# A change to a kernel

A Trainium2 kernel in raw Bass for eight cores. Each change is traced through the code before it is run; then its result is given, and at the end why.

## The inputs

From the reference program:

~~~python
D_MODEL = 1024
BATCH = 8
SEQ = 2048
DEPTH = 1
DEC_BATCH = 128
DEC_SEQ = 8
PAST_LEN = 16384
PAGE_SIZE = 128
D_A = D_MODEL
D_B = D_MODEL
K_A = 3
K_B = 31
PLE_DIM = 256
EPS = 1e-6
LN_EPS = 1e-5
SPLITS = [D_A, 2 * D_A, 3 * D_A, 4 * D_A,
          4 * D_A + D_B, 4 * D_A + 2 * D_B, 4 * D_A + 3 * D_B,
          4 * D_A + 3 * D_B + D_MODEL]
D_IN = 4 * D_A + 3 * D_B + 2 * D_MODEL
kernel_name = "hybrid_shortconv_conformer_conv_decoder_step"
def setup_inputs(seed: int = 0) -> dict:
    key = jax.random.key(seed)
    ks = jax.random.split(key, 24)
    f32 = jnp.float32
    def nrm(k, shape, scale):
        return jax.random.normal(k, shape, f32) * scale
    return {
        "x_prompt": nrm(ks[0], (BATCH, SEQ, D_MODEL), 1.0),
        "x_sample": nrm(ks[1], (DEC_BATCH, DEC_SEQ, D_MODEL), 1.0),
        "state_conv_a": nrm(ks[2], (DEPTH, DEC_BATCH, K_A - 1, D_A), 1.0),
        "state_conv_b": nrm(ks[3], (DEPTH, DEC_BATCH, K_B - 1, D_B), 0.5),
        "p_prompt": nrm(ks[4], (DEPTH, BATCH, SEQ, PLE_DIM), 1.0),
        "p_sample": nrm(ks[5], (DEPTH, DEC_BATCH, DEC_SEQ, PLE_DIM), 1.0),
        "g_mix": 1.0 + nrm(ks[6], (DEPTH, D_MODEL), 0.02),
        "w_in": nrm(ks[7], (DEPTH, D_MODEL, D_IN), D_MODEL ** -0.5),
        "w_conv_a": nrm(ks[8], (DEPTH, K_A, D_A), K_A ** -0.5),
        "w_out_a": nrm(ks[9], (DEPTH, D_A, D_MODEL), D_A ** -0.5),
        "w_conv_b": nrm(ks[10], (DEPTH, K_B, D_B), K_B ** -0.5),
        "b_conv_b": nrm(ks[11], (DEPTH, D_B), 0.02),
        "ln_g": 1.0 + nrm(ks[12], (DEPTH, D_B), 0.02),
        "ln_b": nrm(ks[13], (DEPTH, D_B), 0.02),
        "w_out_b": nrm(ks[14], (DEPTH, D_B, D_MODEL), D_B ** -0.5),
        "w_o": nrm(ks[15], (DEPTH, D_MODEL, D_MODEL), D_MODEL ** -0.5),
        "w_pe": nrm(ks[16], (DEPTH, PLE_DIM, D_MODEL), PLE_DIM ** -0.5),
        "g_ple": 1.0 + nrm(ks[17], (DEPTH, D_MODEL), 0.02),
        "w_pg": nrm(ks[18], (DEPTH, D_MODEL, D_MODEL), D_MODEL ** -0.5),
        "g_final": 1.0 + nrm(ks[19], (D_MODEL,), 0.02),
    }
~~~

## The kernel

This version passes the check below. Parts that the changes do not touch are left out, as marked.

~~~python
import collections
import contextlib
import numpy as np
import concourse.bass as bass
import concourse.mybir as mybir
from concourse.bass_utils import run_bass_kernel_spmd
F32 = mybir.dt.float32
BF16 = mybir.dt.bfloat16
AF = mybir.ActivationFunctionType
ALU = mybir.AluOpType
D = 1024
NCH = 8
EPS = 1e-6
LN_EPS = 1e-5
NTOK = 2176
NP = 1024
NS = 128
TM = NP + NS
NPH = 16
NCOL = 64
W = 2 + NCOL
NRING = 12
NXS = 5
V_GMIX, V_GPLE, V_B2, V_LNG, V_LNB, V_WCA, V_WB = 0, 8, 16, 24, 32, 40, 64
NV = 128
BLOCKS = [
    dict(row0=0, t0=0, ns=0, nt=8, g0=0),
    dict(row0=1024, t0=1024, ns=NS, nt=9, g0=8),
]
def token_rows():
    rows = []
    for b in BLOCKS:
        for ph in range(NPH):
            rows += [b["t0"] + NPH * i + ph for i in range(NCOL)]
    rows += list(range(2048, NTOK))
    return np.array(rows)
def unit_order():
    units = []
    for b in range(len(BLOCKS)):
        o = [("bg", 0), ("bv", 0), ("bg", 1), ("bv", 1)]
        for j in range(NCH):
            o += [("ah", j), ("ac", j), ("az", j), ("ab", j)]
            if j + 2 < NCH:
                o += [("bg", j + 2), ("bv", j + 2)]
        o += [("ga", 0), ("zb", 0), ("zb", 1), ("oa", 0), ("ga", 1), ("oa", 1), ("zb", 2), ("ga", 2), ("oa", 2)]
        o += [("zb", j) for j in range(3, NCH)]
        for j in range(NCH):
            if j >= 3:
                o += [("ga", j), ("oa", j)]
            o += [("gb", j), ("ob", j)]
        units += [(b, kind, j) for kind, j in o]
    return units
UNITS = unit_order()
NU = len(UNITS) // len(BLOCKS)
UPOS = {u: t for t, u in enumerate(UNITS)}
WCOL = dict(bg=5, bv=4, ah=2, ac=1, az=3, ab=0, ga=7, zb=6, gb=8)
NSLOT = [3, 2]
NBANK = [2, 3]
def bank_of(b, kind, j):
    t = UPOS[b, kind, j] - b * NU
    return (t % NSLOT[b]) * NBANK[b]
HEAD_BANK = {("bg", 0): (2, 4), ("bv", 0): (3, 5), ("bg", 1): (0, 6), ("bv", 1): (1, 7)}
def unit_count(b, kind, j):
    return 8 * b + j + 1 + (2 if kind in ("bg", "bv") else 0)
CLOSING = [("gb", 0), ("gb", 1), ("gb", 2)] + [(k, j) for j in range(3, NCH) for k in ("ga", "gb")]
# ... lines 66 to 89 stand in the diff
    p = PAIRS[b].index((kind, t))
    same = [u for u in PAIRS[b][:p] if PAIR_AT[b][u] == PAIR_AT[b][kind, t]]
    return same[-1] if same else None
FIRST = [[0, 1], []]
NEXT = [[[t + 2] if t < 5 else [7, 8] if t == 5 else [] for t in range(8)], [[] for _ in range(9)]]
def x_order():
    o = []
    for b, blk in enumerate(BLOCKS):
        o += [("next", n) for n in FIRST[b]]
        o.append(("own", blk["g0"]))
        for t in range(blk["nt"]):
            if t + 1 < blk["nt"] and not (b == 0 and t == 6):
                o.append(("own", blk["g0"] + t + 1))
            if b == 0 and t == 5:
                o += [("next", 7), ("own", 7), ("next", 8)]
            else:
                o += [("next", n) for n in NEXT[b][t]]
    return o
XORDER = x_order()
XPOS = {u: i for i, u in enumerate(XORDER)}
NX0 = BLOCKS[0]["nt"] + BLOCKS[1]["nt"]
def turn_counts():
    n, out = [0, 0, 0], {}
    for b, blk in enumerate(BLOCKS):
        for t in range(2, blk["nt"]):
            n[t % 3] += 1
            out[b, t] = n[t % 3]
    return out
TURNS = turn_counts()
def stores_before(b, t):
    return t // 3 + ([3, 3, 2][t % 3] if b == 1 else 0)
XBF = {(b, t): 8 * b + t + 1 for b in range(2) for t in range(8)}
def square_order():
    o = [("h", t) for t in range(8)]
    for b, blk in enumerate(BLOCKS):
        g0, nt = blk["g0"], blk["nt"]
        o += [("n", n) for n in FIRST[b]]
        if b == 0:
            for t in range(5):
                o += [("a", t), ("n", t + 2)] + ([("b", t - 1)] if t > 0 else [])
            o += [("a", 5), ("n", 7), ("b", 4), ("n", 8), ("a", 6), ("a", 7), ("b", 5), ("b", 6), ("b", 7)]
            continue
        for t in range(nt):
            o.append(("a", g0 + t))
            if t > 0:
                o.append(("b", g0 + t - 1))
        o.append(("b", g0 + nt - 1))
    return o + [("b", 17)]
SQUARES = square_order()
SQPOS = {k: i for i, k in enumerate(SQUARES)}
COL_HEAD, COL_A, COL_B, COL_N = 0, 8, 25, 43
COUNTERS = (
    ["bg", "bv", "ah", "ac", "az", "ab", "ga", "oa", "zb", "gb", "ob"]
    + ["turned", "conv", "convs", "lnsum", "proj", "turn", "emb", "gate"]
# ... lines 144 to 162 left out
    def wait_ge(self, sem, value):
        if self.passed.get(sem.name, 0) < value:
            self.e.wait_ge(sem, value)
            self.passed[sem.name] = value
def build_program():
    nc = bass.Bass("TRN2", target_bir_lowering=False)
    def din(name, shape):
        return nc.dram_tensor(name, shape, F32, kind="ExternalInput").ap()
    def dout(name, shape):
        return nc.dram_tensor(name, shape, F32, kind="ExternalOutput").ap()
# ... lines 173 to 192 left out
    with contextlib.ExitStack() as st:
        def sb(name, shape, dt):
            return st.enter_context(nc.sbuf_tensor("t_" + name, shape, dt))
        class Region:
# ... lines 197 to 199 left out
            def at(self, lo, n, dt):
# ... lines 201 to 218 left out
        ring = [sb(f"ring{i}", [128, D], BF16) for i in range(NRING)]
        YA = Region("ya", NCH * TM * 2)
        yaT = YA.b.rearrange("p (k n) -> p k n", k=NCH)
        gfin = YA.at(0, D, F32)
        gmixb = YA.at(4096, D, F32)
        pT = YA.at(8192, 2 * TM, BF16).rearrange("p (q n) -> p q n", q=2)
        CB = Region("c", NCH * TM * 4)
        cbuf = CB.f.rearrange("p (k n) -> p k n", k=NCH)
        ybT = CB.at(0, NCH * TM, BF16).rearrange("p (k n) -> p k n", k=NCH)
        mT = CB.at(NCH * TM * 2, NCH * TM, BF16).rearrange("p (k n) -> p k n", k=NCH)
        ybuf = [CB.at(o, D, F32) for o in (0, 4096, 12288)]
        RB = NCOL * W * 2
        WR = Region("wr", 36864)
        wcv = [WR.at(4096 * i, 2 * D, BF16) for i in range(2)]
        RS = [WR.at(8192 + 2048 * i, D, BF16) for i in range(2)]
        tt = [WR.at(12288 + 32 * W * i, 16 * W, BF16).rearrange("p (r w) -> p r w", w=W) for i in range(2)]
        o = 12288 + 64 * W
        R = [WR.at(o + RB * i, RB // 2, BF16) for i in range(2)]
        Zs = WR.at(o + 2 * RB, 768, F32)
        wo_t = [WR.at(2048 * k, D, BF16) for k in range(NCH)]
        wpg_t = [WR.at(16384 + 2048 * k, D, BF16) for k in range(NCH)]
        wpe_t = [WR.at(32768 + 2048 * k, D, BF16) for k in range(2)]
        TA = Region("ta", 3 * TM * 4)
        tas = [TA.at(TM * 4 * i, TM, F32) for i in range(3)]
        u2T = [TA.at(2048 * i, D, BF16).rearrange("p (k t) -> p k t", k=NCH) for i in range(3)]
        junk = TA.at(6144, D, BF16)
        sprod = TA.at(8192, 8 * NS, F32)
        TP = Region("tmp", 6 * TM * 4)
        tmp = [TP.at(TM * 4 * i, TM, F32) for i in range(6)]
        t_gate, t_h, t_z, t_tap, t_Z, t_sq = tmp
        identf = t_Z[:, 0:128]
        Abuf = [TP.at(TM * 4 * i, D, F32) for i in range(3)]
        Bbuf = [TP.at(TM * 4 * (3 + i), D, F32) for i in range(3)]
        SX = 128 + NP + 32 + NS
        XV = Region("xv", 2 * SX * 4 + 3 * 2048)
        sext = [XV.at(SX * 4 * i, SX, F32) for i in range(2)]
        vt = [XV.at(2 * SX * 4 + 2048 * i, D, BF16) for i in range(2)]
        Zv = XV.at(2 * SX * 4 + 4096, D, BF16)
        xs = [XV.at(4096 * i, D, F32) for i in range(4)] + [CB.at(8192, D, F32)]
        AC = Region("acc", 2 * TM * 4)
        accs = AC.at(0, TM, F32)
        accq = AC.at(TM * 4, TM, F32)
        xb = [AC.at(2048 * i, D, BF16) for i in range(2)]
        xn = [AC.at(4096 + 2048 * i, D, BF16) for i in range(2)]
        xh = [AC.at(2048 * i, D, BF16) for i in range(4)]
        ps = st.enter_context(nc.psum_tensor("ps", [128, 8, 512], F32))
        psb = ps.bitcast(BF16)
        psf = ps.rearrange("p b n -> p (b n)")
# ... lines 267 to 271 left out
        pair_out = dict(A=s.hres, T=s.u2c, pe=s.emul, pg=s.gtanh)
# ... lines 273 to 275 left out
        s_wo = [s.wo0, s.wo1, s.wo2, s.wo3, s.wo4, s.wo5, s.wo6, s.wo7]
# ... lines 277 to 307 left out
        def tensor_program(e):
            pe = Engine(e)
            def mm(out, lhsT, rhs, start, stop, pos=None):
                if pos is None:
                    return e.matmul(out, lhsT=lhsT, rhs=rhs, start=start, stop=stop, skip_group_check=True)
                return e.matmul(out, lhsT=lhsT, rhs=rhs, start=start, stop=stop, tile_position=pos,
                                skip_group_check=True)
            def slot_free(t):
# ... lines 316 to 319 left out
                elif t - n >= NSLOT[b]:
                    ob, okind, oj = UNITS[t - NSLOT[b]]
                    pe.wait_ge(unit_out[okind], unit_count(ob, okind, oj))
                elif b == 1:
                    for kind, i in PAIRS[0][-5:]:
                        p = pair_of(0, kind, i)
                        if p < 6 and (p in (0, 2) if t == n else p in (2, 4)):
                            pe.wait_ge(pair_out[kind], i + 1)
            def weights(t):
                pe.wait_ge(s_w[t % NRING], 16 * (t // NRING + 1))
                return ring[t % NRING]
            def columns(b):
                return [(0, 512), (512, 1024)] + ([(1024, TM)] if BLOCKS[b]["ns"] else [])
            def from_u(b, kind, j):
# ... lines 334 to 336 left out
                for lo, hi in columns(b):
# ... lines 338 to 342 left out
                    for k in range(NCH):
                        i = mm(pf(b, kind, j, lo, hi), w[:, 128 * k:128 * k + 128], uT[:, k, lo:hi], k == 0, k == 7)
                i.then_inc(unit_done[kind], 1)
            def from_y(b, kind, j):
# ... lines 347 to 349 left out
                for k in range(NCH):
                    pe.wait_ge(s.ya if kind == "oa" else s.yb, 8 * b + k + 1)
                    src = yaT if kind == "oa" else ybT
                    for lo, hi in columns(b):
                        i = mm(pf(b, kind, j, lo, hi), w[:, 128 * k:128 * k + 128], src[:, k, lo:hi], k == 0, k == 7)
                i.then_inc(unit_done[kind], 1)
            def conv(b, j):
# ... lines 357 to 362 left out
                elif j > 0:
# ... lines 364 to 370 left out
                for r in range(16):
                    for q in range(4):
                        g = 16 * q + r
                        i = mm(psf[32 * q:32 * q + 32, 3072 + 64 * r:3072 + 64 * r + 64],
                               wcv[v][0:96, 32 * g:32 * g + 32], R[v][0:96, g * W:g * W + NCOL], True, True, (0, 32 * q))
                i.then_inc(s.conv, 1)
            def conv_s(j):
# ... lines 378 to 380 left out
                for r in range(16):
                    for q in range(4):
                        g = 16 * q + r
                        i = mm(psf[32 * q:32 * q + 32, 3072 + 32 * r:3072 + 32 * r + 32],
# ... lines 385 to 388 left out
            def head():
                pe.wait_ge(s.zero, 1)
                def fill(n):
                    for _ in range(n):
                        mm(ps[:, 1, :], Zv[:, 0:128], Zv[:, 0:512], True, True)
# ... lines 394 to 399 left out
                    for k in range(NCH):
                        i = e.transpose(out=psb[:, 6 + t % 2, 128 * k:128 * k + 128],
                                        in_=xh[t % 4][:, 128 * k:128 * k + 128], identity=idb[:])
                    i.then_inc(s.turned, 1)
                def part(u, lo, hi):
                    b_, kind, j = UNITS[u]
                    bank = HEAD_BANK[kind, j][lo // 512]
                    w = weights(u)
                    pe.wait_ge(s.ut, hi // 128)
                    for k in range(NCH):
                        i = mm(ps[:, bank, lo % 512:lo % 512 + hi - lo], w[:, 128 * k:128 * k + 128], uT[:, k, lo:hi],
                               k == 0, k == 7)
                    return i
                for t in range(5):
                    turn(t)
                    fill(6)
                turn(5)
                fill(2)
                part(0, 0, 512).then_inc(s.bg, 1)
                turn(6)
                part(1, 0, 512).then_inc(s.bv, 1)
                turn(7)
                part(0, 512, 768)
                part(1, 512, 768)
                part(0, 768, 1024).then_inc(s.bg, 1)
                part(1, 768, 1024).then_inc(s.bv, 1)
                part(2, 0, 512).then_inc(s.bg, 1)
                part(2, 512, 1024).then_inc(s.bg, 1)
                part(3, 0, 512).then_inc(s.bv, 1)
                part(3, 512, 1024).then_inc(s.bv, 1)
            def norm_sums(b):
                TQ = (NP + BLOCKS[b]["ns"]) // 4
                pe.wait_ge(s.csum, 8 * b + 8)
                pe.wait_ge(s.csumsq, 7 * b + 7)
                for q in range(4):
                    for bank, src in ((6, accs), (7, accq)):
                        i = mm(ps[32 * q:32 * q + 32, bank, 0:TQ], onesq[:], src[:, TQ * q:TQ * q + TQ], True, True,
                               (0, 32 * q))
                i.then_inc(s.lnsum, 1)
            def pair_free(b, kind, t):
                before = pair_before(b, kind, t)
                if before is not None:
                    okind, ot = before
                    if okind == "T":
                        pe.wait_ge(s.u2c, 2 * b + 2)
                    else:
                        pe.wait_ge(pair_out[okind], BLOCKS[b]["g0"] + ot + 1)
            def proj(b, t):
                pair_free(b, "A", t)
                p = pair_of(b, "A", t)
                for k in range(NCH):
                    pe.wait_ge(s.m, 8 * b + k + 1)
                    pe.wait_ge(s_wo[k], 16 * (b + 1))
                    for h in range(2):
# ... lines 454 to 459 stand in the diff
                pe.wait_ge(s.pt, 16 * (b + 1))
                for q in range(2):
                    pe.wait_ge(s_we[q], 16 * (b + 1))
                    for h in range(2):
                        i = mm(ps[:, p + h, :], pT[:, q, 128 * t:128 * t + 128], wpe_t[q][:, 512 * h:512 * h + 512],
                               q == 0, q == 1)
                i.then_inc(s.emb, 1)
            def gate(b, t):
                pair_free(b, "pg", t)
                p = pair_of(b, "pg", t)
                if t < 2:
                    pe.wait_ge(s.u2c, 2 * b + t + 1)
                else:
                    pe.wait_ge(s_u2d[t % 3], 16 * TURNS[b, t])
                closing = b == 1 and t == 8
                order = [(k, h) for h in range(2) for k in range(NCH)] if closing else \
                    [(k, h) for k in range(NCH) for h in range(2)]
                for k, h in order:
                    pe.wait_ge(s.wscaled, 8 * b + k + 1)
                    i = mm(ps[:, p + h, :], u2T[t % 3][:, k, :], wpg_t[k][:, 512 * h:512 * h + 512], k == 0, k == 7)
                    if closing and k == 7:
                        i.then_inc(s.gate, 1)
                if not closing:
                    i.then_inc(s.gate, 1)
            def turn_tile(b, t):
                pe.wait_ge(s.xbf, XBF[b, t])
                for k in range(NCH):
                    i = e.transpose(out=psb[:, pair_of(b, "T", 0) + t, 128 * k:128 * k + 128],
                                    in_=xb[t][:, 128 * k:128 * k + 128], identity=idb[:])
                i.then_inc(s.turn, 1)
            for b, blk in enumerate(BLOCKS):
                if b == 0:
                    head()
                else:
                    for j in range(2):
                        from_u(b, "bg", j)
                        from_u(b, "bv", j)
                for j in range(NCH):
                    from_u(b, "ah", j)
                    if b == 0 and j == 1:
                        conv(b, 0)
                    elif 1 < j < 7 or b == 1 and j > 0:
                        conv(b, j)
                    from_u(b, "ac", j)
                    if b == 1 and j == 7:
                        conv_s(7)
                    elif j == 7:
                        conv(b, 7)
                    from_u(b, "az", j)
                    if (b, j) in ((1, 0), (0, 1)):
                        conv(b, j)
                    elif b == 1 and j < 7:
                        conv_s(j)
                    from_u(b, "ab", j)
                    if j + 2 < NCH:
                        from_u(b, "bg", j + 2)
                        if b == 1 and j == 0:
                            conv_s(0)
                        from_u(b, "bv", j + 2)
                for kind, j in (u[1:] for u in UNITS[b * NU + 6 * NCH:(b + 1) * NU]):
                    if kind in ("oa", "ob"):
                        from_y(b, kind, j)
                    else:
                        from_u(b, kind, j)
# ... lines 524 to 544 stand in the diff
                ac.wait_ge(s.squared, SQPOS[kind, i])
                e.activation(out=dst[:, 0:n], in_=src, func=AF.Square, scale=0.0625 if kind == "a" else 0.03125,
                             accum_out=ssq[:, col:col + 1]).then_inc(s.squared, 1)
            def head_tanh(j, h):
                n = 2 * j + h + 1
                ac.wait_ge(s.bg, n)
                dst = t_gate if j == 0 else t_sq
                bank = HEAD_BANK["bg", j][h]
                e.activation(out=dst[:, 512 * h:512 * h + 512], in_=ps[:, bank, :], func=AF.Tanh,
                             scale=0.5).then_inc(s.e_bg, 1)
            def glu_tanh(b, j):
                c, T = 8 * b + j, NP + BLOCKS[b]["ns"]
                ac.wait_ge(s.bg, c + 3)
                if b == 1 and j == 0:
                    ac.wait_ge(s.eadd, 7)
                ac.wait_ge(s.e_bv, c + 2)
                e.activation(out=t_gate[:, 0:T], in_=pf(b, "bg", j, 0, T), func=AF.Tanh, scale=0.5).then_inc(s.e_bg, 1)
            def conv_halo(b, j):
                c, v = 8 * b + j, j % 2
                if b == 0:
                    ac.wait_ge(s.tt, c + 1)
                    e.copy(out=halo_t[:, j, :, :], in_=tt[v][:, :, 64:66]).then_inc(s.vkept, 1)
                else:
                    ac.wait_ge(s.vkept, j + 1)
                    if j >= 2:
                        ac.wait_ge(s_rr[v], 192 * (c // 2))
                    else:
                        ac.wait_ge(s.proj if j == 0 else s.gate, 8)
                    e.copy(out=tt[v][:, :, 0:2], in_=halo_t[:, j, :, :]).then_inc(s.vhalo, 1)
            def sample_history(j):
                v = j % 2
                ac.wait_ge(s_vh[v], 16 * (j // 2 + 1))
                e.activation(out=RS[v][0:96, :], in_=RS[v][0:96, :], func=AF.Copy, scale=2.0).then_inc(s.vhist, 1)
            def square_conv(b, j):
                c, T = 8 * b + j, NP + BLOCKS[b]["ns"]
                ac.wait_ge(s.t2, c + 1)
                if b == 1:
                    ac.wait_ge(s.csamp, j + 1)
                if j == 0:
                    dst = accq
                    if b == 0:
                        ac.wait_ge(s.ut, 8)
                    else:
                        ac.wait_ge(s.xnn, 9)
                        ac.wait_ge(s.und0, 16 * 5)
                        ac.wait_ge(s.und1, 16 * 4)
                else:
                    dst = t_sq
                    ac.wait_ge(s.csumsq, 7 * b + j - 1)
                    ac.wait_ge(s.e_bv, 4)
                    if b == 1:
                        ac.wait_ge(s.yout, 8)
                e.activation(out=dst[:, 0:T], in_=cbuf[:, j, 0:T], func=AF.Square, bias=vcol(V_B2, j)).then_inc(s.csq, 1)
            def short_in(b, j):
# ... lines 599 to 617 left out
            def short_shift(b, j):
                c, F = 8 * b + j, sext[j % 2]
                tail = F[:, 128 + 14 * 64:1152].rearrange("p (r n) -> p r n", r=2)
                ac.wait_ge(s.sext, c + 1)
                e.copy(out=F[:, 0:128].rearrange("p (r n) -> p r n", r=2)[:, :, 1:64],
                       in_=tail[:, :, 0:63]).then_inc(s.slast, 1)
                if b == 0:
                    ac.wait_ge(s.shalo, c + 1)
                    e.copy(out=halo_s[:, j, :].unsqueeze(2), in_=tail[:, :, 63:64]).then_inc(s.skept, 1)
                else:
                    e.copy(out=skeep[:, j, 0:2].unsqueeze(2), in_=tail[:, :, 63:64])
# ... lines 629 to 637 left out
            def merge_gate(b, kind, j):
# ... lines 639 to 646 left out
                else:
# ... lines 648 to 651 left out
                    elif p < 4:
# ... lines 653 to 658 left out
            def norm_gate(b, j):
# ... lines 660 to 663 left out
                elif j < 3:
# ... lines 665 to 676 left out
            def rows_bf16(b, t):
                g = BLOCKS[b]["g0"] + t
                ac.wait_ge(s.hres, g + 1)
                if t in (2, 3):
                    ac.wait_ge(s.turn, 2 * b + t - 1)
                elif t > 3:
                    ac.wait_ge(s_u2d[(t - 2) % 3], 16 * TURNS[b, t - 2])
                e.copy(out=xb[t % 2], in_=Abuf[t % 3]).then_inc(s.xbf, 1)
            def gate_tanh(b, t, h=None):
                g, p = BLOCKS[b]["g0"] + t, pair_of(b, "pg", t)
# ... lines 687 to 695 left out
            def next_squares(n, ahead=False):
                k, there = x_slot("next", n)
                ac.wait_ge(s_xs[k], there)
                square_rows("n", n, xs[k], COL_N + n, dst=xb[1] if ahead else junk)
# ... lines 700 to 715 left out
            for b, blk in enumerate(BLOCKS):
                nt, g0 = blk["nt"], blk["g0"]
                if b == 1:
                    glu_tanh(b, 0)
                    conv_halo(b, 0)
                    glu_tanh(b, 1)
                    conv_halo(b, 1)
                    sample_history(0)
                for j in range(NCH):
                    short_in(b, j)
                    if b == 0 and j < 2:
                        conv_halo(b, j)
                    elif b == 0 and j + 1 < NCH:
                        conv_halo(b, j)
                    if b == 0 and j == 1:
                        square_conv(b, 0)
                    if b == 0 and 1 < j < 7:
                        square_conv(b, j)
                    short_shift(b, j)
                    short_gate(b, j)
                    if b == 0 and j in (1, 7):
                        square_conv(b, j)
                    if b == 1 and j > 0:
                        square_conv(b, j)
                    if j + 2 < NCH:
                        glu_tanh(b, j + 2)
                        if b == 1:
                            if j == 0:
                                square_conv(b, 0)
                            conv_halo(b, j + 2)
                    if b == 1 and j + 1 < NCH:
                        sample_history(j + 1)
                    if b == 0 and j == 6:
                        conv_halo(b, 7)
                merge_gate(b, "ga", 0)
                norm_gate(b, 0)
                norm_gate(b, 1)
                merge_gate(b, "ga", 1)
                norm_silu(b, 0)
                norm_gate(b, 2)
                norm_silu(b, 1)
                merge_gate(b, "ga", 2)
                norm_silu(b, 2)
                for j in range(3, NCH):
                    norm_gate(b, j)
                    norm_silu(b, j)
                for j in range(NCH):
                    if j >= 3:
                        merge_gate(b, "ga", j)
                    merge_gate(b, "gb", j)
                    if j >= 4:
                        scale_gate_rows(b, 2 * j - 8)
                        scale_gate_rows(b, 2 * j - 7)
                for n in FIRST[b]:
                    next_squares(n, True)
                def row_squares(t):
                    ac.wait_ge(s.eadd, g0 + t + 1)
                    square_rows("b", g0 + t, Bbuf[t % 3], COL_B + g0 + t)
# ... lines 774 to 788 stand in the diff
                    next_squares(7)
                    rows_bf16(b, 6)
                    row_squares(4)
                    next_squares(8)
                    rows_bf16(b, 7)
                    gate_tanh(b, 5)
                    own_squares(6)
                    own_squares(7)
                    gate_tanh(b, 6)
                    row_squares(5)
                    gate_tanh(b, 7)
                    row_squares(6)
                    row_squares(7)
                    continue
                for t in range(nt):
                    if t > 0:
                        gate_tanh(b, t - 1)
# ... lines 806 to 812 stand in the diff
                        gate_tanh(b, t, 1)
                    if t > 0:
                        row_squares(t - 1)
                t = nt - 1
                if b == 1:
                    row_root(g0 + t - 1)
                    for h in range(2):
                        ac.wait_ge(s.eadd, g0 + nt + h)
                        square_rows("b", g0 + t + h, Bbuf[t % 3][:, 512 * h:512 * h + 512], COL_B + g0 + t + h, 512)
                    row_root(g0 + t)
                    ac.wait_ge(s.yout, g0 + nt + 1)
                    e.dma_start(out=y_d[NTOK - 128:NTOK, 512:1024], in_=ybuf[t % 3][:, 512:1024]).then_inc(s.yh1, 16)
        def vector_program(e):
            dv = Engine(e)
            def head_value(j, h):
                n = 2 * j + h + 1
                dv.wait_ge(s.bv, n)
                dv.wait_ge(s.e_bg, n)
                src = t_gate if j == 0 else t_sq
                lo, hi = 512 * h, 512 * h + 512
                e.scalar_tensor_tensor(out=vt[j][:, lo:hi], in0=src[:, lo:hi], scalar=1.0,
                                       in1=ps[:, HEAD_BANK["bv", j][h], :], op0=ALU.add, op1=ALU.mult).then_inc(s.e_bv, 1)
            def glu_value(b, j):
                c, v, T = 8 * b + j, j % 2, NP + BLOCKS[b]["ns"]
                dv.wait_ge(s.e_bg, c + 3)
                dv.wait_ge(s.bv, c + 3)
                dv.wait_ge(s.zv, c - 1)
                if b == 1 and j < 2:
                    dv.wait_ge(s.hres, 8)
                    dv.wait_ge(s.xnn, 9)
                val = pf(b, "bv", j, 0, T)
                i = e.scalar_tensor_tensor(out=vt[v][:, :], in0=t_gate[:, 0:NP], scalar=1.0, in1=val[:, 0:NP],
                                           op0=ALU.add, op1=ALU.mult)
                if b == 1:
                    if j >= 2:
                        dv.wait_ge(s.vks, j - 1)
                        dv.wait_ge(s.stap, 8 * (j - 1))
                    e.scalar_tensor_tensor(
                        out=vkeep[v][:, 0:32].rearrange("p (h c) -> p h c", c=2),
                        in0=phases(t_gate[:, 0:NP])[:, :, 62:64], scalar=1.0, in1=phases(val[:, 0:NP])[:, :, 62:64],
                        op0=ALU.add, op1=ALU.mult)
                    i = e.scalar_tensor_tensor(out=vkeep[v][:, 32:160], in0=t_gate[:, NP:T], scalar=1.0,
                                               in1=val[:, NP:T], op0=ALU.add, op1=ALU.mult)
                i.then_inc(s.e_bv, 1)
            def by_phases(b, j):
                c, v = 8 * b + j, j % 2
                dv.wait_ge(s.e_bv, 2 * c + 2 if c < 2 else c + 3)
                if c > 0:
                    dv.wait_ge(s.tt, c)
                vin = vt[v].rearrange("p (h b n) -> p b h n", h=NPH, b=2)
                zout = Zv.rearrange("p (b r h c) -> p b h r c", b=2, r=16, h=NPH)
                for n in range(2):
                    i = e.transpose(out=zout[:, n], in_=vin[:, n])
                i.then_inc(s.zv, 1)
# ... lines 867 to 871 left out
                if b == 1 and j < 2:
                    dv.wait_ge(s.proj if j == 0 else s.gate, 8)
# ... lines 874 to 893 left out
            def taps(b, j, ks):
# ... lines 895 to 898 left out
                for k in ks:
# ... lines 900 to 903 left out
                    elif c > 0:
# ... lines 905 to 931 left out
            def conv_turn(b, j):
                c = 8 * b + j
                dv.wait_ge(s.t1, c + 1)
                if b == 1:
                    dv.wait_ge(s.proj, 8)
# ... lines 937 to 973 left out
            def norm_factors(b):
# ... lines 975 to 981 left out
                e.transpose(out=sums, in_=ps[:, 6, 0:TQ])
                e.transpose(out=sqs, in_=ps[:, 7, 0:TQ]).then_inc(s.lnv, 1)
# ... lines 984 to 999 left out
            def merged(b, kind, j):
# ... lines 1001 to 1017 left out
                e.tensor_tensor(out=mT[:, j, 0:T], in0=tas[j % 3][:, 0:T], in1=g[:, 0:T],
# ... lines 1019 to 1035 left out
            def last_rows_bf16():
                g, p = 16, pair_of(1, "A", 8)
                k, there = x_slot("own", g)
                dv.wait_ge(s.proj, g + 1)
                dv.wait_ge(s_xs[k], there)
                dv.wait_ge(s_u2d[6 % 3], 16 * TURNS[1, 6])
                e.scalar_tensor_tensor(out=halves(xb[0]), in0=ps[:, p:p + 2, :], scalar=0.5, in1=halves(xs[k]),
                                       op0=ALU.mult, op1=ALU.add).then_inc(s.xlast, 1)
            def tile_turned(b, t):
                dv.wait_ge(s.turn, 2 * b + t + 1)
                e.tensor_copy(out=u2T[t], in_=psb[:, pair_of(b, "T", 0) + t, :].rearrange("p (k t) -> p k t", t=128)
                              ).then_inc(s.u2c, 1)
            def residual(b, t):
                g, p = BLOCKS[b]["g0"] + t, pair_of(b, "A", t)
                k, there = x_slot("own", g)
                dv.wait_ge(s.proj, g + 1)
                dv.wait_ge(s_xs[k], there)
                if t >= 3:
                    dv.wait_ge(s.xbf, g - 2)
                    dv.wait_ge(s.squared, SQPOS["a", g - 3] + 1)
                    dv.wait_ge(s.eadd, g - 2)
                e.scalar_tensor_tensor(out=halves(Abuf[t % 3]), in0=ps[:, p:p + 2, :], scalar=0.5, in1=halves(xs[k]),
                                       op0=ALU.mult, op1=ALU.add).then_inc(s.hres, 1)
            def gated(b, t, h=None):
                g, p = BLOCKS[b]["g0"] + t, pair_of(b, "pe", t)
                B = Bbuf[t % 3]
# ... lines 1062 to 1067 left out
            def embedded(b, t, h=None):
                g = BLOCKS[b]["g0"] + t
                A, B = Abuf[t % 3], Bbuf[t % 3]
                lo, hi = (0, D) if h is None else (512 * h, 512 * h + 512)
                dv.wait_ge(s.emul, g + 1 + (h or 0))
                e.scalar_tensor_tensor(out=B[:, lo:hi], in0=B[:, lo:hi], scalar=0.5, in1=A[:, lo:hi], op0=ALU.mult,
# ... lines 1074 to 1090 left out
            def next_rows(n):
                k, there = x_slot("next", n)
                dv.wait_ge(s.nrs, n + 1)
                dv.wait_ge(s.gmix, 16)
                dv.wait_ge(s_xs[k], there)
                if n >= 2:
                    dv.wait_ge(s_und[n % 2], 16 * (n // 2))
                else:
                    dv.wait_ge(s.nadd, 8)
                e.scalar_tensor_tensor(out=xn[n % 2], in0=xs[k], scalar=rsd[:, COL_N + n:COL_N + n + 1], in1=gmixb,
                                       op0=ALU.mult, op1=ALU.mult).then_inc(s.xnn, 1)
# ... lines 1102 to 1139 left out
            for b, blk in enumerate(BLOCKS):
                nt, g0 = blk["nt"], blk["g0"]
# ... lines 1142 to 1144 left out
                        by_phases(b, j)
                for j in range(NCH):
                    if b == 1 and j > 0 or 1 < j < 7:
                        conv_out(b, j)
                        conv_turn(b, j)
                    elif j == 1:
                        conv_out(b, 0)
                        conv_turn(b, 0)
                    short_in(b, j)
                    if b == 0 and j == 7:
                        conv_out(b, j)
                        conv_turn(b, j)
                    if b == 1 and j == 7:
                        sample_conv_out(7)
                    taps(b, j, [0, 1])
                    if b == 1 and j == 7:
                        norm_sums(b, 7)
                    if b == 0 and j > 0:
                        norm_sums(b, j - (j == 1))
                    if (b, j) in ((1, 0), (0, 1)):
                        conv_out(b, j)
                        conv_turn(b, j)
                    elif b == 1 and j < 7:
                        sample_conv_out(j)
                    taps(b, j, [2])
                    short_gate(b, j)
                    short_out(b, j)
                    if b == 0 and j == 1:
                        norm_sums(b, 1)
                    if b == 1 and j == 0:
                        sample_conv_out(0)
                        norm_sums(b, 0)
                    if b == 1 and 0 < j < 7:
                        norm_sums(b, j)
                    if j + 2 < NCH:
                        glu_value(b, j + 2)
                        by_phases(b, j + 2)
                norm_factors(b)
                merged(b, "oa", 0)
                norm(b, 0)
                norm(b, 1)
                if b == 1:
                    merged(b, "oa", 1)
                norm_out(b, 0)
                if b == 0:
                    merged(b, "oa", 1)
                norm(b, 2)
                norm_out(b, 1)
                merged(b, "oa", 2)
                for j in range(2, NCH):
                    if j + 1 < NCH:
                        norm(b, j + 1)
                    norm_out(b, j)
                for j in range(NCH):
# ... lines 1199 to 1217 stand in the diff
                    gated(b, 4)
                    residual(b, 6)
                    embedded(b, 4)
                    next_rows(7)
                    residual(b, 7)
                    out_rows(b, 4)
                    next_rows(8)
                    gated(b, 5)
                    embedded(b, 5)
                    gated(b, 6)
                    embedded(b, 6)
                    out_rows(b, 5)
                    gated(b, 7)
                    embedded(b, 7)
                    out_rows(b, 6)
                    out_rows(b, 7)
# ... lines 1234 to 1242 stand in the diff
                        residual(b, t + 1)
                    out_rows(b, t - 1)
                gated(b, nt - 2)
                embedded(b, nt - 2)
                t = nt - 1
                if b == 1:
                    for h in range(2):
                        gated(b, t, h)
                        embedded(b, t, h)
                    row_reciprocal(g0 + t - 1)
                    out_rows(b, t - 1)
                    c0 = COL_B + g0 + t
                    dv.wait_ge(s.squared, SQPOS["b", g0 + nt] + 1)
                    e.tensor_tensor(out=ssq[:, c0:c0 + 1], in0=ssq[:, c0:c0 + 1], in1=ssq[:, c0 + 1:c0 + 2],
                                    op=ALU.add).then_inc(s.zero, 1)
                    row_reciprocal(g0 + t)
                    out_rows(b, t, 0)
                    out_rows(b, t, 1)
        def gpsimd_program(e):
            po = Engine(e)
            def weight(t):
                if t >= len(UNITS):
                    return
                if t >= NRING:
                    b, kind, j = UNITS[t - NRING]
                    po.wait_ge(unit_done[kind], unit_count(b, kind, j))
                e.dma_start(out=ring[t % NRING][:, :], in_=w_src(t)).then_inc(s_w[t % NRING], 16)
            made = [0]
            def inv_root(kind, i, col, out_sem):
                po.wait_ge(s.squared, SQPOS[kind, i] + 1)
                e.tensor_scalar(out=ssq[:, col:col + 1], in0=ssq[:, col:col + 1],
                                scalar1=4.0 * EPS if kind == "a" else EPS, scalar2=None,
                                op0=ALU.add).then_inc(s.msq, 1)
                made[0] += 1
                po.wait_ge(s.msq, made[0])
                e.tensor_tensor(out=rsd[:, col:col + 1], in0=ssq[:, col:col + 1], in1=mhalf[:, 0:1],
                                op=ALU.pow).then_inc(out_sem, 1)
            def conv_weight(b, j):
                c, v = 8 * b + j, j % 2
                if j >= 2:
                    po.wait_ge(s.conv, c - 1)
                    if b == 1:
                        po.wait_ge(s.convs, j - 1)
                elif b == 1:
                    po.wait_ge(s.proj, 8)
                e.dma_start(out=wcv[v][0:96, :], in_=w_cv[j, :, :]).then_inc(s_cw[v], 16)
            def sample_history(j):
                v = j % 2
                if j >= 2:
                    po.wait_ge(s.convs, j - 1)
                else:
                    po.wait_ge(s.proj, 8)
                e.dma_start(out=RS[v][0:96, :], in_=sb_d[j, :, :]).then_inc(s_vh[v], 16)
            def sample_taps(j):
# ... lines 1297 to 1321 left out
            def resident(b, n):
# ... lines 1323 to 1328 left out
                if n < 8:
                    e.dma_start(out=wo_t[n], in_=w_o[128 * n:128 * n + 128, :]).then_inc(s_wo[n], 16)
                elif n < 16:
# ... lines 1332 to 1348 left out
            for b, blk in enumerate(BLOCKS):
                nt, g0, n0 = blk["nt"], blk["g0"], b * NU
# ... lines 1351 to 1376 left out
                for n in FIRST[b]:
# ... lines 1378 to 1395 left out
                for t in range(nt):
                    inv_root("a", g0 + t, COL_A + g0 + t, s.ars)
                    if 0 < t and t + 1 < nt:
                        inv_root("b", g0 + t - 1, COL_B + g0 + t - 1, s.brs)
        def sync_program(e):
# ... lines 1401 to 1421 left out
            def shifted(b, j):
# ... lines 1423 to 1430 left out
                elif b == 1:
# ... lines 1432 to 1455 left out
            for b, blk in enumerate(BLOCKS):
                nt, g0 = blk["nt"], blk["g0"]
# ... lines 1458 to 1491 left out
                for n in FIRST[b]:
# ... lines 1493 to 1500 left out
                for t in range(nt):
                    if t + 1 < nt:
# ... lines 1503 to 1515 left out
                sp.wait_ge(s.yout, g0 + nt)
                if b == 0:
                    e.dma_start(out=y_d[rows(b, nt - 1), :], in_=ybuf[(nt - 1) % 3]).then_inc(s_yd[(nt - 1) % 3], 16)
                else:
                    e.dma_start(out=y_d[NTOK - 128:NTOK, 0:512], in_=ybuf[(nt - 1) % 3][:, 0:512]).then_inc(s.yh0, 16)
# ... lines 1521 to 1616 left out
~~~

## The check

Each version is built for the chip and then run in the instruction-level simulator with its race detector on. The run must end, and the outputs must be finite and agree with the reference within bounds. A version can fail by a data race, a semaphore race, a deadlock, NaN or inf, wrong values, a read of memory that it has not written, or a refusal by the build. The simulator fills memory that was never written with NaN and refuses most reads of bytes that still belong to an earlier tile. The race detector takes semaphore waits and drains, with what follows from them, as order. Queue order serves between TensorE's matmuls and transposes, except in the row-tile case below; on another engine it does not order a compute instruction's write after an earlier compute instruction's read, whatever the distance. It also counts as data races, when nothing orders them, two engines on one PSUM bank and 32-partition quadrant, reads included; two matmuls from different row tiles of one tiling mode into one bank and quadrant; and two Pool instructions in which different Q7 cores both read or both write the same 16 partitions, the cores being counted from each operand's start partition. A wait on an engine's compute instruction covers its earlier compute instructions. Most reads of SBUF or PSUM bytes last written under another tensor's name are refused, padding included.

## Change 1, to the kernel above

~~~diff
--- before.py
+++ after.py
@@ -66,24 +66,22 @@
 def closing_tmp(kind, j):
     return CLOSING.index((kind, j)) % 4
 def pair_order(nt, ahead):
-    o = [("A", 0), ("A", 1), ("T", 0)]
+    o = [("A", 0), ("A", 1), ("A", 2), ("T", 0)]
     for t in range(nt):
         o += [("pe", t)]
         if ahead and t + 3 == nt:
             o += [("A", nt - 1)]
         o += [("pg", t)]
-        if t + 2 < nt and not (ahead and t + 3 == nt):
+        if 0 < t and t + 2 < nt and not (ahead and t + 3 == nt):
             o += [("A", t + 2)]
     return o
 PAIRS = [pair_order(8, True), pair_order(9, False)]
-def pair_table(order, last):
-    ring = [6, 0, 4, 2]
-    cut = len(order) - len(last)
+def pair_table(order, ring, tail):
+    cut = len(order) - len(tail)
     at = {u: ring[i % 4] for i, u in enumerate(order[:cut])}
-    for u, i in zip(order[cut:], last):
-        at[u] = ring[(cut + i) % 4]
+    at.update(zip(order[cut:], tail))
     return at
-PAIR_AT = [pair_table(PAIRS[0], (0, 1, 3, 0, 2)), pair_table(PAIRS[1], ())]
+PAIR_AT = [pair_table(PAIRS[0], (6, 4, 0, 2), (0, 4, 2, 6, 0, 2, 6, 4)), pair_table(PAIRS[1], (6, 0, 4, 2), ())]
 def pair_of(b, kind, t):
     return PAIR_AT[b][kind, t]
 def pair_before(b, kind, t):
@@ -454,6 +452,18 @@
                         i = mm(ps[:, p + h, :], mT[:, k, 128 * t:128 * t + 128], wo_t[k][:, 512 * h:512 * h + 512],
                                k == 0, k == 7)
                 i.then_inc(s.proj, 1)
+            def first_proj(b):
+                for ks in (range(NCH - 1), (NCH - 1,)):
+                    for t in range(2):
+                        p = pair_of(b, "A", t)
+                        for k in ks:
+                            pe.wait_ge(s.m, 8 * b + k + 1)
+                            pe.wait_ge(s_wo[k], 16 * (b + 1))
+                            for h in range(2):
+                                i = mm(ps[:, p + h, :], mT[:, k, 128 * t:128 * t + 128],
+                                       wo_t[k][:, 512 * h:512 * h + 512], k == 0, k == 7)
+                        if k == 7:
+                            i.then_inc(s.proj, 1)
             def embed(b, t):
                 pair_free(b, "pe", t)
                 p = pair_of(b, "pe", t)
@@ -524,21 +534,20 @@
                     if kind == "ga" and j == 0:
                         norm_sums(b)
                 pe.wait_ge(s.lnv, 6 * (b + 1))
-                proj(b, 0)
                 pe.wait_ge(s.e_oa, 8 * b + 8)
                 pe.wait_ge(s.e_gb, 8 * b + 8)
-                proj(b, 1)
+                first_proj(b)
                 pe.wait_ge(s.e_ob, 8 * b + 8)
+                proj(b, 2)
                 turn_tile(b, 0)
-                for kind, t in PAIRS[b][3:]:
+                turn_tile(b, 1)
+                for kind, t in PAIRS[b][4:]:
                     if kind == "A":
                         proj(b, t)
                     elif kind == "pe":
                         embed(b, t)
                     else:
                         gate(b, t)
-                        if t == 0:
-                            turn_tile(b, 1)
         def scalar_program(e):
             ac = Engine(e)
             def square_rows(kind, i, src, col, n=D, dst=junk):
@@ -774,15 +783,17 @@
                 def own_squares(t):
                     square_rows("a", g0 + t, Abuf[t % 3], COL_A + g0 + t)
                 rows_bf16(b, 0)
+                rows_bf16(b, 1)
                 if b == 0:
                     own_squares(0)
-                    rows_bf16(b, 1)
                     next_squares(2)
+                    rows_bf16(b, 2)
                     for t in range(1, 5):
                         gate_tanh(b, t - 1)
                         own_squares(t)
                         next_squares(t + 2)
-                        rows_bf16(b, t + 1)
+                        if t > 1:
+                            rows_bf16(b, t + 1)
                         row_squares(t - 1)
                     gate_tanh(b, 4)
                     own_squares(5)
@@ -806,7 +817,9 @@
                     if t + 1 == nt:
                         ac.wait_ge(s.hres, g0 + nt)
                     own_squares(t)
-                    if t + 2 < nt:
+                    if t == 0:
+                        rows_bf16(b, 2)
+                    elif 1 < t and t + 2 < nt:
                         rows_bf16(b, t + 1)
                     if t + 1 == nt:
                         gate_tanh(b, t, 0)
@@ -1199,19 +1212,19 @@
                     if j >= 3:
                         merged(b, "oa", j)
                     merged(b, "ob", j)
-                for n in FIRST[b][:1]:
+                for n in FIRST[b]:
                     next_rows(n)
                 residual(b, 0)
-                for n in FIRST[b][1:]:
-                    next_rows(n)
+                residual(b, 1)
                 tile_turned(b, 0)
-                residual(b, 1)
                 tile_turned(b, 1)
+                residual(b, 2)
                 if b == 0:
                     next_rows(2)
                     for t in range(1, 5):
                         gated(b, t - 1)
-                        residual(b, t + 1)
+                        if t > 1:
+                            residual(b, t + 1)
                         embedded(b, t - 1)
                         next_rows(t + 2)
                         out_rows(b, t - 1)
@@ -1234,9 +1247,9 @@
                     continue
                 for t in range(1, nt - 1):
                     gated(b, t - 1)
-                    if t + 2 < nt:
+                    if 1 < t and t + 2 < nt:
                         residual(b, t + 1)
-                    else:
+                    elif t > 1:
                         last_rows_bf16()
                     embedded(b, t - 1)
                     if t + 2 == nt:
~~~

### Trace

1. The diff, hunk by hunk.
 - `pair_order`, `pair_table`, `PAIR_AT`: A2 moves ahead of T0. Block 0 gets ring (6,4,0,2) and an eight-entry tail. Touches PSUM pairs.
 - `first_proj`: new. A0 and A1 run k=0..6, then k=7. Touches `s.m`, `s_wo`, `s.proj`.
 - PE tail: `first_proj`, e_ob wait, `proj(b,2)`, both turns, then `PAIRS[b][4:]`.
 - ACT: `rows_bf16` 1 and 2 earlier, in both blocks (xb, `s.xbf`).
 - Vector: `next_rows` of FIRST both before `residual(0)`; residuals 1 and 2 earlier; the b=1 loop conditions follow.

2. Block 0 table, 25 units, cut 17. A0:6 A1:4 A2:0 T0:2 pe0:6 pg0:4 pe1:0 pg1:2 A3:6 pe2:4 pg2:0 A4:2 pe3:6 pg3:4 A5:0 pe4:2 pg4:6, then tail A6:0 pe5:4 A7:2 pg5:6 pe6:0 pg6:2 pe7:6 pg7:4. Block 1, ring (6,0,4,2), 28 units: A0:6 A1:0 A2:4 T0:2 pe0:6 pg0:0 pe1:4 pg1:2 A3:6 ... A8:2 pe7:6 pg7:0 pe8:4 pg8:2. Every unit has one pair, and A3..A8 come once each (t=1..6).

3. Can `first_proj` write banks whose last unit is still being read? NU is 88. Block 0 has three slots of two banks: gb7 is unit 86, 86%3=2, banks 4,5; ob7 is 87, slot 0, banks 0,1; oa7 is 85, banks 2,3. The first pass does not wait for m=8, so ob7 may still be unread; it touches pairs 6 and 4 only. Pair 6 is freed by `pe.wait_ge(s.lnv, 6 * (b + 1))`, pair 4 by `pe.wait_ge(s.e_gb, 8 * b + 8)`. Block 1 has two slots of three banks: gb7 in 0-2, ob7 in 3-5. A1 in pair 0 is behind e_gb. A2 (pair 0 in block 0, pair 4 in block 1) follows the e_ob wait. T0 in banks 2,3 follows e_oa, e_gb and e_ob in both blocks. Closed; the differing rings are exactly what the two layouts need.

4. Do the interleaved groups damage one another? A0 and A1 lie in different banks. The Trainium skill's PSUM page says a first matmul clears written-bits only in the bank it writes, so A0's partial sum survives A1's start and k=7 adds to it. `if k == 7` is false after the first pass (k is 6) and true after the second, so `s.proj` rises once for t=0, then once for t=1.

5. `turn_tile` has no `pair_free`. T0 is first in pair 2 in both blocks, and step 3 frees it. The next user, pg1, meets `okind == "T"` and waits u2c 2b+2, which covers both copies.

6. Does the block 0 order deadlock on PE, ACT and Vector? PE: first_proj, A2, turn 0 (xbf 1), turn 1 (xbf 2), pe0 (hres 1), pg0 (hres 2, u2c 1), pe1 (hres 3), pg1 (u2c 2), A3 (emul 1). Vector: residual 0, 1, copies 0, 1, residual 2 (proj 3), next_rows 2, then t=1: gated 0, embedded 0; t=2: gated 1, residual 3 (proj 4, eadd 1). ACT: rows 0, 1, squares, rows 2 (hres 3, turn 1), gate_tanh 0. Each wait points backwards.
 Middle: A4 waits gtanh 2, A5 gtanh 3, residual 5 in trip 4 follows gated 3. Tail: A6 waits hres 6; pe5 gtanh 4; A7 emul 5, which gated 4 gives before `residual(b, 7)`; pg5 gtanh 5; pe6 hres 7; pg6 hres 8; pe7 gtanh 6; pg7 emul 6. No cycle.

7. Block 1 loops. Vector t=2..6 gives residuals 3..7, and t=7 `last_rows_bf16`, as `elif t > 1` excludes t=1. ACT: t=0 gives rows 2, t=2..6 rows 3..7. PE: A8 waits gtanh of pg5; pg8 in pair 2 waits hres 17, incremented after `last_rows_bf16` on the same engine, so both readers of A8 are covered.

8. Is xb safe with `rows_bf16(b, 1)` moved? In block 0, `next_squares(n, True)` writes xb[1] on ACT, and the removed distance held `own_squares(0)`, whose squared wait ordered that write. The copy now waits only hres 2. But both `next_rows` now precede `residual(b, 0)`, and `next_rows(1)` waits `s.nrs` 2. `inv_root` starts with `po.wait_ge(s.squared, SQPOS[kind, i] + 1)`; the call site that feeds nrs is left out. Given that, hres 1 already implies the xb[1] squares are complete. Closed by the moved `next_rows`. Rows 2 into xb[0] waits turn 2b+1; rows 3 into xb[1] waits turn 2b+2.

9. Does `next_rows(1)` before `residual(0)` need anything later? It waits nrs 2, gmix, its x slot and nadd 8. `next 1` is position 1 in XORDER, before own 0, and its squares precede every row copy. No cycle. xn[1] lies over accq, whose PE readers precede lnv and so nadd.

10. Abuf[2] is tmp[2], written earlier by residual 2. Earlier gate readers on Vector come before m=8, which proj 3 implies; the same chain covers u2T[2], over tas. Residual 3 into Abuf[0] still waits xbf, squared and eadd. The SQUARES order a0, n2, a1, n3, b0 still matches the ACT program.

11. Does the input of residual 2 arrive? XORDER: n0 n1 o0 o1 n2 o2. By position in a ring of five, o2 reuses n0's slot, free after `next_rows(0)`. Residual 2 now precedes `next_rows(2)`, where before it followed. If SP waited for xnn 3 (the n2 transpose) in trip 0 before loading own 2 in trip 1, the two would block each other. The body of that SP loop and `x_slot` are left out; printed lines show only the `if t + 1 < nt:` head. This remains open and is not counted as a fault.

12. Block boundary: `PAIRS[0][-5:]` is pg5, pe6, pg6, pe7, pg7 at 6,0,2,6,4. The old table gave ring[(20+0,1,3,0,2)%4] = 6,0,2,6,4, the same. `slot_free` therefore meets the true last users of pairs 0, 2 and 4, and pair 6 still ends with pe7.

13. Weighing: banks, groups, counts and printed wait chains all close. The riskiest new access is the early copy into xb[1], closed by `next_rows(1)` before `residual(0)` through nrs and squared. The remaining doubt is a hang through the unprinted SP order of step 11. The forecast is a pass.

Verdict before the run: it passes the check (chance of passing: 66 in 100).

### Result

The version passed the check. It also gave the right result on a Trainium2 chip.

## Why change 1 passed

A near version failed with a data race:

~~~text
PsumBankConflict: PSUM bank conflict (core 0): DVE READ(ps) and the earlier PE WRITE(ps) both use PSUM bank 0, partitions 0-31, and nothing orders them: the earlier instruction is PE instruction #2085 and engine DVE is only synchronized with PE instructions through #2066.
Prior Instruction I-2382 :  PE Matmult out=[dt.float32@ps_set:[[4096, 128], [1, 512]]] in=[dt.bfloat16@t_wr_set+2048:[[18432, 128], [1, 512]], dt.bfloat16@t_c_set+11648:[[18432, 128], [1, 128]]] start_tensor_calc=False stop_tensor_calc=False tile_size=(128, 128) tile_position=(0, 0) 
[cut]
~~~

From that version to this one:

~~~diff
--- before.py
+++ after.py
@@ -77,12 +77,10 @@
     return o
 PAIRS = [pair_order(8, True), pair_order(9, False)]
-def pair_table(order, last):
-    ring = [6, 0, 4, 2]
-    cut = len(order) - len(last)
+def pair_table(order, ring, tail):
+    cut = len(order) - len(tail)
     at = {u: ring[i % 4] for i, u in enumerate(order[:cut])}
-    for u, i in zip(order[cut:], last):
-        at[u] = ring[(cut + i) % 4]
+    at.update(zip(order[cut:], tail))
     return at
-PAIR_AT = [pair_table(PAIRS[0], (0, 1, 3, 0, 2)), pair_table(PAIRS[1], ())]
+PAIR_AT = [pair_table(PAIRS[0], (6, 4, 0, 2), (0, 4, 2, 6, 0, 2, 6, 4)), pair_table(PAIRS[1], (6, 0, 4, 2), ())]
 def pair_of(b, kind, t):
     return PAIR_AT[b][kind, t]
~~~

The weakest place is `first_proj(b)`, which runs k=0..6 of A0 and A1 with `s.m` only up to 8b+7 and before `pe.wait_ge(s.e_ob, 8 * b + 8)`. In block 0, ob7 is unit 87, and 87 % 3 = 0 puts it in banks 0 and 1, still to be read. The line that keeps A1 out of them is `PAIR_AT = [pair_table(PAIRS[0], (6, 4, 0, 2), ...`: A1 takes pair 4, where gb7 (86 % 3 = 2) was, freed by the `s.e_gb` wait. A2 takes pair 0 only after the `s.e_ob` wait.

The near version kept `ring = [6, 0, 4, 2]` in block 0, so A1 was in pair 0. Its message names a PE write to bank 0 whose operands decode, from element offsets, to `wo_t[2]` (2048 = 2 * 1024) and `mT` at k=2, t=1 (11648 = 9216 + 2 * 1152 + 128). The DVE read is likely `merged(b, "ob", 7)` of block 0; the message does not name it.

In block 1, ob7 (87 % 2 = 1) is in banks 3 to 5, so ring (6,0,4,2) is right there. The deciding rule, stated by the check and the PSUM page, is that two engines on one bank and quadrant need an order.

The trace in hindsight. The forecast was right. Step 3 decided it: it placed ob7 of block 0 in banks 0 and 1 and saw why the two blocks need different rings, which is the near version's fault. The result settles the doubt of step 11: no hang comes from the SP order. Steps 8 and 9 leaned on left-out lines for `nrs` and `nadd`, and step 11 on the unprinted `x_slot` and SP loop.

To carry over. When a matmul group is started ahead of a wait that used to precede it, recompute for each block which banks the last units' readers still hold, and check that the early group's pair is freed by a wait that remains before it.
